# A change to a kernel

A Trainium2 kernel in raw Bass. Each change is traced through the code before it is run; then its result is given, and at the end why.

## The inputs

From the reference program:

~~~python
D_MODEL = 1024
BATCH = 1
SEQ = 1024
DEPTH = 1
DEC_BATCH = 8
DEC_SEQ = 4
PAST_LEN = 512
PAGE_SIZE = 128
CONV_W = D_MODEL // 4
POOL_W = D_MODEL // 4
N_HEADS = 8
HEAD_DIM = (D_MODEL - CONV_W - POOL_W) // N_HEADS
NSA_W = N_HEADS * HEAD_DIM
KV_HEADS = 2
GQA_GROUP = N_HEADS // KV_HEADS
KV_W = KV_HEADS * HEAD_DIM
CONV_WIDTH = 31
CONV_BUF = CONV_WIDTH - 1
POOL_WINDOWS = (2, 4, 8, 16)
POOL_GROUP_W = POOL_W // len(POOL_WINDOWS)
POOL_BUF = max(POOL_WINDOWS) - 1
CMP_STRIDE = 16
CMP_BLOCK = 2 * CMP_STRIDE
SLC_BLOCK = 64
SLC_TOPK = 16
WINDOW = 512
Q_BLOCK = 128
NUM_BUCKETS = 32
MAX_DISTANCE = 128
D_FF = -(-(8 * D_MODEL) // (3 * 256)) * 256
EPS = 1e-6
NEG = -1e30
FORCE = 1e4
OFF_POOL = 2 * CONV_W
OFF_Q = OFF_POOL + POOL_W
OFF_KV = OFF_Q + NSA_W
OFF_GATE = OFF_KV + 6 * KV_W
IN_W = OFF_GATE + 3 * N_HEADS
kernel_name = 'hybrid_conv_pool_nsa_decoder_step'
~~~

The reference program's inputs, by name, type and shape:

~~~text
x_prompt: float32 [1, 1024, 1024]
x_sample: float32 [8, 4, 1024]
cache_cmp_kv: float32 [1, 40, 128, 2, 2, 64]
cache_slc_kv: float32 [1, 40, 128, 2, 2, 64]
cache_win_kv: float32 [1, 8, 512, 2, 2, 64]
state_conv: float32 [1, 8, 30, 256]
state_pool: float32 [1, 8, 15, 256]
page_table: int32 [8, 4]
rel_bias: float32 [32, 8]
norm1: float32 [1, 1024]
w_in: float32 [1, 1024, 2072]
conv_dw: float32 [1, 31, 256]
conv_b: float32 [1, 256]
conv_ln_g: float32 [1, 256]
conv_ln_b: float32 [1, 256]
pool_w: float32 [1, 4, 64, 64]
pool_scale: float32 [1, 256]
cmp_pe_k: float32 [1, 32, 64]
cmp_wk: float32 [1, 32, 64, 64]
cmp_pe_v: float32 [1, 32, 64]
cmp_wv: float32 [1, 32, 64, 64]
w_out: float32 [1, 1024, 1024]
norm2: float32 [1, 1024]
w_gu: float32 [1, 1024, 5632]
w_down: float32 [1, 2816, 1024]
final_norm: float32 [1024]
~~~

## The kernel

This version passes the check below. Parts that the changes do not touch are left out, as marked.

~~~python
import math
from contextlib import ExitStack
import numpy as np
import concourse.bass as bass
from concourse import mybir
F32 = mybir.dt.float32
F32R = mybir.dt.float32r
I32 = mybir.dt.int32
ALU = mybir.AluOpType
ACT = mybir.ActivationFunctionType
AX = mybir.AxisListType.X
P = 128
D = 1024
T = 1024
NB, NS = 8, 4
TS = NB * NS
TT = T + TS
NT = T // P
KD = D // P
PAST, PAGE = 512, 128
NPG = PAST // PAGE
CONV_W, POOL_W, NH, HD, KVH = 256, 256, 8, 64, 2
GQ = NH // KVH
# ... lines 24 to 26 left out
STRIDE, CBLK, WINDOW = 16, 32, 512
NCMP = T // STRIDE - 1
# ... lines 29 to 31 left out
EPS, NEG = 1e-6, -1e30
OFF_POOL, OFF_Q = 2 * CONV_W, 2 * CONV_W + POOL_W
OFF_KV = OFF_Q + NH * HD
KVC = 6 * KVH * HD
KVG = KVC + 3 * NH
# ... lines 37 to 43 left out
NF = KF // FT
# ... lines 45 to 50 left out
C_ID, C_OH, C_MN, C_MW, C_MC = 0, 128, 416, 480, 484
C_GM, C_VA, C_IW, C_FX, C_SEL, C_END = 612, 636, 637, 639, 669, 925
# ... lines 53 to 58 stand in the diff
    big = e + (np.log(np.maximum(n, 1).astype(np.float32) / e) / math.log(MAXD / e) * (BUCKETS - e)).astype(np.int32)
    return np.where(n < e, n, np.minimum(big, BUCKETS - 1))
# ... lines 61 to 69 left out
def constants():
# ... lines 71 to 90 left out
        for br in range(3):
# ... lines 92 to 97 left out
    tri = np.where(np.arange(P)[:, None] >= np.arange(P)[None, :], NEG, 0).astype(np.float32)
# ... lines 99 to 101 left out
SJOBS = [(G, br) for G in range(2) for br in range(3)]
NSJ = len(SJOBS)
def s_width(j):
    return P if SJOBS[j][1] == 0 else PAST + TS
def s_groups(j):
# ... lines 107 to 139 stand in the diff
NZ = len(ZTILES) + GQ
EARLY_CP = 3
def turn_units():
    keys = [("cp", b, kv) for b in range(EARLY_CP) for kv in range(2)]
# ... lines 144 to 146 left out
    for j in range(-2, NSJ):
        if j + 2 < NSJ and SJOBS[j + 2][1] > 0:
            keys += [("kp", j + 2, b) for b in range(4)]
        if j >= 0:
            keys += [("P", j, k) for k in range(len(s_groups(j)))]
# ... lines 152 to 164 stand in the diff
        def sem(name):
            return ctx.enter_context(nc.semaphore(name))
        def sb(name, shape, at=ctx, dt=F32):
            return at.enter_context(nc.sbuf_tensor(name, shape, dt))
# ... lines 169 to 172 left out
        bank = [t[:, 512 * k:512 * k + 512] for t in (psA, psB, psC, psD) for k in range(2)]
        scores = [psA, psB]
        cpk = sb("cpk", [P, C_END])
        avg = sb("avg", [P, P])
        featT = sb("featT", [P, KD, TT])
# ... lines 178 to 183 stand in the diff
        posk = small[:, 37:39]
        sums = [small[:, 41:45], small[:, 45:49]]
        rec = [small[:, 49:53], small[:, 60:64]]
# ... lines 187 to 189 left out
        kvtok = sb("kvtok", [P, NT + 1, KVG], mid)
        qT = sb("qT", [P, GQ, TT], mid)
        keysT = sb("keysT", [P, 2, T], mid)
        knewT = sb("knewT", [P, 2, TS], mid)
        btab = sb("btab", [P, NH, 256], mid)
        ctab = sb("ctab", [P, NH, CMPN], mid)
        stab = sb("stab", [P, 320], mid)
        tri = sb("tri", [P, P], mid)
# ... lines 198 to 228 left out
        lastT = stin[0:32, :, :]
        early.close()
# ... lines 231 to 238 stand in the diff
        kcT = sb("kcT", [P, KC_N - 1], late)
        vcT = sb("vcT", [P, KC_N - 1], late)
        vctok = sb("vctok", [P, 3, P], late)
        probT = [probTb[:, k, :] for k in range(NPT)]
# ... lines 243 to 250 left out
        WP = (64, T, 5 * P)
        wide = sb("wide", [P, 2, GQ, WP[1]], late2)
        narrow = sb("narrow", [P, 2 * GQ * (WP[2] + WP[0])], late2)
        sprob = [narrow[:, WP[2] * k:WP[2] * k + WP[2]] for k in range(2)]
# ... lines 255 to 268 stand in the diff
            return pages[:, 4 * pj + b] if pj < 2 else \
                wide[:, pj - 2, b, :].rearrange("p (n c) -> p n c", n=NPG)
# ... lines 271 to 292 left out
        names = (
            "const_in table_in gain_in x_in0 x_in1 x_in2 x_in3 x_in4 x_in5 x_in6 x_in7 x_in8 state_in w_in0 w_in1 w_in2 kvw_in chan_in poolw_in "
            "tri_in table_mm table_ev fvec_ev fvec_out btab_in tsel_done prep "
            "sq_done ms_done rstd_done xn_done turn_x evac_xa evac_xd state_turn state_ev "
            "z_mm sig_done glu_done zc_done kv_mm kv_ev gates_done valid_done last_out "
# ... lines 298 to 304 stand in the diff
        s = {n: sem(n) for n in names}
        cpage = [sem(f"cmp_page{b}") for b in range(NB)]
        block = ctx.enter_context(nc.Block())
# ... lines 308 to 313 stand in the diff
            parts = []
            if at < T:
                n = min(w, T - at)
                parts.append((0, n, t[:, c, start + at:start + at + n]))
# ... lines 318 to 320 left out
        def half(w, par):
# ... lines 322 to 338 left out
        def _(sp):
# ... lines 340 to 411 left out
            sp.wait_ge(s["late_zero"], 2)
            def load_cmpw(q):
                kv, l0 = q // 4, 8 * (q % 4)
                if q >= 3:
                    sp.wait_ge(s["cmpw_used"], q - 2)
# ... lines 417 to 420 left out
            def load_pages(pj):
                G, br = pj // 2, 1 + pj % 2
                if pj == 2:
                    sp.wait_ge(s["cmpw_used"], 8)
                for b in range(4):
                    slot = page_slot(pj, b)
                    if pj < 2:
                        sp.wait_ge(s["turn_fill"], UNIT[("cp", 4 * pj + b, 1)] + 1)
# ... lines 429 to 438 left out
            for q in range(3, 8):
# ... lines 440 to 453 stand in the diff
                slot = raw(m, m % 2)
                cols = slice(P * m, P * m + P)
                sp.dma_start(slot[:, 0:4, :], A["w_out"][0, 0:512, cols].rearrange("(k p) n -> p k n", p=P)
                             ).then_inc(s[f"raw_in{m % 2}"], 16)
                for g in range(KVH):
                    rows = 512 + GQ * HD * g
                    sp.dma_start(slot[HD * g:HD * g + HD, 4:8, :], A["w_out"][0, rows:rows + GQ * HD, cols].rearrange(
                        "(r d) n -> d r n", d=HD)).then_inc(s[f"raw_in{m % 2}"], 16)
# ... lines 462 to 473 left out
            sp.dma_start(gB[:, :], A["final_norm"][None, :].to_broadcast([P, D])).then_inc(s["gain3_in"], 16)
# ... lines 475 to 483 left out
        def _(pe):
# ... lines 485 to 538 left out
            for m in range(1, NZ):
# ... lines 540 to 548 left out
                if m == 7:
# ... lines 550 to 554 left out
                    for c in range(2):
                        turn_tile(bank[7][0:TS, P * c:P * c + P], newcols[:, c, :], P)
                        mm = turn_tile(bank[7][0:TS, 256 + P * c:256 + P * c + P], newcols[:, 2 + c, :], P)
                    mm.then_inc(s["last_turn"], 1)
            nturn = [0]
            def turn(key, parts, first=None):
                u = UNIT[key]
# ... lines 562 to 568 stand in the diff
                mm.then_inc(s["turn_fill"], 1)
# ... lines 570 to 572 left out
            def channel_mean(src, done):
                for n, (at, w) in enumerate(lnchunks):
                    for c in range(2):
                        mm = pe.matmul(bank[4 + n][:, 0:w], avg[:, :], src(c, at, w), start=(c == 0), stop=(c == 1))
                mm.then_inc(s[done], 1)
# ... lines 578 to 581 left out
            for i in range(NT + 1):
# ... lines 583 to 585 left out
                for hf in range(2):
                    for k in range(KD):
                        mm = pe.matmul(bank[2 * (i % 2) + hf][0:n, 0:hk], featT[:, k, P * i:P * i + n],
                                       kvw[:, k, hk * hf:hk * hf + hk], start=(k == 0), stop=(k == KD - 1))
                mm.then_inc(s["kv_mm"], 1)
# ... lines 591 to 663 left out
            def values(j, k):
# ... lines 665 to 668 left out
                pe.wait_ge(s["turn_drain"], UNIT[("P", j, k)] + 1)
                if br == 0:
                    mm = pe.matmul(o[:, 0:P], pt[:, 0:P], vctok[:, 1 + i, :], start=True, stop=True)
                else:
                    for b in range(4):
                        r = slice(32 * b, 32 * b + 32)
                        ob = o[r, P * br:P * br + P]
                        if k == 0:
                            slot = page_slot(2 * i + br - 1, b)
                            for x in range(NPG):
                                mm = pe.matmul(ob, pt[:, P * x + 32 * b:P * x + 32 * b + 32], slot[:, x, P:2 * P],
                                               start=(x == 0), stop=False)
                        else:
                            c = 256 * br + P
                            mm = pe.matmul(ob, pt[0:TS, 32 * b:32 * b + 32], kvtok[0:TS, NT, c:c + P],
                                           start=False, stop=True)
                mm.then_inc(s["probT_used"], 1)
            def turn_out(o):
                pe.wait_ge(s["out_done"], 1 + o)
                turn(("o", o), [(0, P, osmp[o])])
            pend = []
            for j in range(-2, NSJ):
# ... lines 691 to 694 left out
                pe.wait_ge(s["exp_done"], j + 1)
                for k, grp in enumerate(s_groups(j)):
# ... lines 697 to 699 left out
                    pend.append((j, k))
                if j == 3:
                    turn_out(0)
            values(*pend.pop())
# ... lines 704 to 748 stand in the diff
            p_values(*pend.pop())
            def unit_chunk(par, nk, mH, mL, n, ready):
                at, cw = chunks[n]
                for k in range(nk):
                    ready(n, k)
                    for wt, mv in ((wH, mH), (wH, mL), (wL, mH)):
                        mm = pe.matmul(bank[3 * par + n][:, 0:cw], wt[:, par, k, :], mv[:, k, at:at + cw],
                                       start=(k == 0 and mv is mH and wt is wH), stop=(k == nk - 1 and wt is wL))
                if n == 2:
                    mm.then_inc(s["unit_mm"], 1)
# ... lines 759 to 763 left out
            def turn_back(u0, srcT, m):
                for q in range(3):
# ... lines 766 to 768 left out
                    for x in range(3):
                        i = 3 * q + x
                        n = tile_rows(i)
                        mm = turn_tile(bank[6 + q0[0] % 2][0:n, P * x:P * x + P], srcT[:, P * i:P * i + n], P)
# ... lines 773 to 779 stand in the diff
                         lambda n, k: pe.wait_ge(s["mixL_done"], k + 1) if m == n == 0 else None)
# ... lines 781 to 807 left out
            def dn(f, w):
                last = not isinstance(f, int) or f < NF - 1
# ... lines 810 to 830 left out
        def _(sc_):
# ... lines 832 to 873 left out
            def drain(key, copies):
                u = UNIT[key]
                assert u == nturn[0]
                nturn[0] += 1
                sc_.wait_ge(s["turn_fill"], u + 1)
                for dst, srcfn in copies:
                    op = sc_.copy(dst, srcfn(bank[4 + u % 2]))
                op.then_inc(s["turn_drain"], 1)
# ... lines 882 to 914 left out
            for c in range(2):
                sc_.wait_ge(s["pool_mm"], c + 1)
                for n, (at, w) in enumerate(chunks):
                    op = sc_.activation(featT[:, 2 + c, at:at + w], bank[POOL_BANKS[c][n]][:, 0:w], ACT.Copy,
                                        scale=pscale[:, c:c + 1])
                op.then_inc(s["mix_done"], 1)
            sc_.activation(kvtok[:, 0:NT, KVC:KVG], kvtok[:, 0:NT, KVC:KVG], ACT.Sigmoid).then_inc(s["gates_done"], 1)
            sc_.activation(kvtok[0:TS, NT, KVC:KVG], kvtok[0:TS, NT, KVC:KVG], ACT.Sigmoid).then_inc(s["gates_done"], 1)
            for w in range(2):
                drain(("knew", w), [(knewT[:, w, :], lambda b: b[:, 0:TS])])
            for ty in range(4):
                for hf in range(2):
                    dst = (ckT[:, NB * PAST:], cvT[:, NB * PAST:], keysT[:, 0], keysT[:, 1])[ty]
                    drain(("kT", ty, hf), [(dst[:, 512 * hf:512 * hf + 512], lambda b: b)])
            for kv in range(2):
# ... lines 930 to 936 stand in the diff
                for b_ in range(4):
                    kb = KUNIT[("kp", j, b_)]
                    if kb >= 2:
                        sc_.wait_ge(s["keys_used"], kb - 1)
                    drain(("kp", j, b_), [(kpT[kb % 2], lambda b: b)])
            def drain_prob(j, k):
                pu = PUNIT[("P", j, k)]
                if pu >= NPT:
                    sc_.wait_ge(s["probT_used"], pu - NPT + 1)
                grp = s_groups(j)[k]
                n, w = grp[0][1], P * len(grp)
                drain(("P", j, k), [(probT[pu % NPT][0:n, 0:w], lambda b: b[0:n, 0:w])])
            def expo(j):
                G, br = SJOBS[j]
                sc_.wait_ge(s["score_in"], j + 1)
                if j >= 2:
                    sc_.wait_ge(s["turn_fill"], UNIT[("P", j - 2, len(s_groups(j - 2)) - 1)] + 1)
                sc_.activation(sprob[j % 2][:, 0:s_width(j)], scores[j % 2][:, 0:s_width(j)], ACT.Exp,
                               bias=nmax[:, j % 4:j % 4 + 1], accum_out=sums[G][:, br:br + 1]).then_inc(s["exp_done"], 1)
            def drain_out(o):
                copies = []
                for g in range(KVH):
                    gp = slice(HD * g, HD * g + HD)
# ... lines 960 to 962 left out
                drain(("o", o), copies)
            for j in range(-2, NSJ):
# ... lines 965 to 970 left out
                for k in range(len(s_groups(j))):
                    drain_prob(j, k)
                    if k == 0 and j + 1 < NSJ:
                        expo(j + 1)
                if j == 3:
# ... lines 976 to 1021 stand in the diff
                if at:
                    sc_.wait_ge(s["sq3"], at)
                sc_.activation(sqb2[base - 1][0:n, :], xt[0:n, i, :], ACT.Square, accum_out=stat[0:n, i:i + 1]
                               ).then_inc(s["sq3"], 1)
            sqb2 = [aH_sq, sqb]
# ... lines 1027 to 1033 stand in the diff
                    round_w(m + 1, (m + 1) % 2, KD)
                sc_.wait_ge(s["unit_mm"], m + 1)
# ... lines 1036 to 1052 left out
            def gu(f, w):
                par = gu_par[0] % 2
                gu_par[0] += 1
                for x in range(2 * FT):
# ... lines 1057 to 1060 left out
                    for n in range(3):
# ... lines 1062 to 1065 left out
                        else:
                            sc_.wait_ge(s["hid_done"], F * 3 + (n + 1))
                            at, cw = chunks[n]
                            sc_.copy(aH[:, par, x // 2, at:at + cw], hid[:, n, :]).then_inc(s["aH_done"], 1)
# ... lines 1070 to 1083 left out
        def _(dve):
# ... lines 1085 to 1173 left out
            dve.wait_ge(s["dve"], chain[0])
            dve.engine_nop().then_inc(s["conv_done"], 1)
# ... lines 1176 to 1186 left out
            for c in range(2):
                dve.tensor_tensor(yc[:, c, :], yc[:, c, :], ystd, ALU.mult).then_inc(s["norm_done"], 1)
# ... lines 1189 to 1202 left out
            dve.tensor_scalar(kvtok[:, 0, KVC:KVC + NH], kvtok[:, 0, KVC:KVC + NH], cpk[:, C_VA:C_VA + 1], None, ALU.mult
                              ).then_inc(s["valid_done"], 1)
            for kv, dst in ((0, kcT), (1, vcT)):
                dve.wait_ge(s["cmpw_used"], 4 * (kv + 1))
# ... lines 1207 to 1212 stand in the diff
            for G in range(2):
                link(dve.tensor_tensor(gjunk[:, 24 * G:24 * G + 24], bank[2 + G][:, 0:24], cpk[:, C_GM:C_GM + 24], ALU.mult))
                op = dve.tensor_reduce(sgate[:, 3 * G:3 * G + 3], gjunk[:, 24 * G:24 * G + 24].rearrange(
                    "p (a h) -> p a h", h=NH), AX, ALU.add)
            op.then_inc(s["gate_ev"], 1)
            dve.wait_ge(s["gate_ev"], 1)
            dve.wait_ge(s["btab_in"], 16)
            dve.wait_ge(s["tri_in"], 16)
            def biased_max(job, sc, w, adds):
                dve.wait_ge(s["score_mm"], job + 1)
                for at, tab in adds:
                    n = tab.free_size()
                    op = dve.tensor_tensor(sc[:, at:at + n], sc[:, at:at + n], tab, ALU.add)
                link(op)
                if job >= 4:
                    dve.wait_ge(s["exp_done"], job - 3)
                dve.tensor_reduce(nmax[:, job % 4:job % 4 + 1], sc[:, 0:w], AX, ALU.max, negate=True
                                  ).then_inc(s["score_in"], 1)
            def s_biased_max(j):
                G, br = SJOBS[j]
                if br == 0:
                    adds = [(0, stab[:, 192:320])]
                else:
                    adds = [(384, stab[:, 0:128]), (512, stab[:, 128 + 32 * G:160 + 32 * G])]
# ... lines 1237 to 1239 left out
            def finish(G):
                su, rc, o, dst = sums[G][:, 0:3], rec[G][:, 0:3], bank[6 + G], osmp[G]
                dve.wait_ge(s["exp_done"], 3 * G + 3)
                link(dve.reciprocal(rc, su))
                link(dve.tensor_tensor(rc, rc, sgate[:, 3 * G:3 * G + 3], ALU.mult))
                dve.wait_ge(s["probT_used"], PUNIT[("P", 3 * G + 2, 1)] + 1)
                link(dve.tensor_scalar(dst, o[:, 0:P], rc[:, 0:1], None, ALU.mult))
                link(dve.scalar_tensor_tensor(out=dst, in0=o[:, P:2 * P], scalar=rc[:, 1:2], in1=dst, op0=ALU.mult, op1=ALU.add))
                dve.scalar_tensor_tensor(out=dst, in0=o[:, 2 * P:3 * P], scalar=rc[:, 2:3], in1=dst, op0=ALU.mult,
                                         op1=ALU.add).then_inc(s["out_done"], 1)
# ... lines 1250 to 1253 left out
                    finish(0)
            finish(1)
# ... lines 1256 to 1298 stand in the diff
                cols = slice(P * m, P * m + P)
                for q in range(3):
# ... lines 1301 to 1374 left out
        def _(pool):
# ... lines 1376 to 1401 left out
            pool.dma_start(scratch.ap(), fvec[:, None, :].to_broadcast([NH, P, BAND])).then_inc(s["fvec_out"], 16)
# ... lines 1403 to 1418 left out
            for c in range(2):
# ... lines 1420 to 1423 left out
                if c == 0:
                    pool.tensor_tensor(b[hi, 3:], a[hi, 3:], a[hi, 1:-2], ALU.add).then_inc(s["pairsum"], 1)
# ... lines 1426 to 1432 left out
                else:
                    plink(pool.tensor_tensor(b[:, 3:], a[:, 3:], a[:, 1:-2], ALU.add))
                    plink(pool.tensor_tensor(a[:, 7:], b[:, 7:], b[:, 3:-4], ALU.add))
                    pool.tensor_tensor(b[hi, 15:], a[hi, 15:], a[hi, 7:-8], ALU.add).then_inc(s["pairsum"], 1)
            pool.wait_ge(s["pairsum"], 2)
            pool.memset(qbd[:, :, :], 0.0).then_inc(s["late_zero"], 1)
            pool.wait_ge(s["kv_mm"], NT + 1)
            pool.wait_ge(s["pool_mm"], 2)
            pool.memset(cmpw[:, :, :, :], 0.0).then_inc(s["late_zero"], 1)
            pool.wait_ge(s["late_zero"], 2)
            for g in range(KVH):
                gp = slice(HD * g, HD * g + HD)
                for G in range(2):
                    for b_ in range(4):
                        dst = qbd[gp, G, 32 * b_ + 16 * g:32 * b_ + 16 * g + 16].rearrange("p (r t) -> p r t", t=NS)
                        at = T + 16 * G + NS * b_
                        op = pool.tensor_copy(dst, qT[gp, :, at:at + NS])
            op.then_inc(s["qbd_done"], 1)
            pool.wait_ge(s["kv_ev"], NT + 1)
            for br, name in ((0, "cmp"), (1, "slc")):
                store(out[f"new_{name}_prompt"].rearrange("(i p) n -> p i n", p=P), kvtok[:, 0:NT, 256 * br:256 * br + 256])
                store(out[f"new_{name}_sample"], kvtok[0:TS, NT, 256 * br:256 * br + 256])
            store(out["new_win_prompt"].rearrange("(i p) n -> p i n", p=P), kvtok[:, NT - WINDOW // P:NT, 512:768])
# ... lines 1456 to 1484 stand in the diff
            pool.memset(yT[:, :, :], 0.0).then_inc(s["y_add"], 1)
            rstds("ms3", "rstd3", NT + 1)
STORES = 3 + 4 + 1 + NB
# ... lines 1488 to 1515 left out
~~~

## The check

Each version is built for the chip and then run in the instruction-level simulator with its race detector on. The run must end, and the outputs must be finite and agree with the reference within bounds. A version can fail by a data race, a semaphore race, a deadlock, NaN or inf, wrong values, a read of memory that it has not written, or a refusal by the build. The simulator fills memory that was never written with NaN and refuses most reads of bytes that still belong to an earlier tile.

## Change 1, to the kernel above

~~~diff
--- before.py
+++ after.py
@@ -53,6 +53,7 @@
 CMPN = 15
 KC_L = NB * PAST + TT
 KC_N = KC_L // STRIDE - 1
+QS_AT = 224000
 def bucket(n):
     n = np.asarray(n)
     e = BUCKETS // 2
@@ -107,33 +108,39 @@
     w = s_width(j)
     cols = [(c, min(P, w - c)) for c in range(0, w, P)]
     return [cols[k:k + 4] for k in range(0, len(cols), 4)]
-ORDER = [(0, 1), (0, 0), (0, 2), (1, 1), (1, 0), (1, 2)]
+BOTH = 2
+ORDER = [(0, 1), (0, 2), (BOTH, 0), (1, 1), (1, 2)]
+NORD = len(ORDER)
 GROUPS = [(i, g, br) for i in range(NT) for g, br in ORDER]
 NG = len(GROUPS)
 LAG = 3
-PSETS = 6
+PSETS = NORD
 def g_width(n):
     i, _, br = GROUPS[n]
     return 8 * i + 7 if br == 0 else P * (i + 1) if br == 1 else P * min(i + 1, 5)
 def g_tiles(n):
-    return [(c, min(P, g_width(n) - c)) for c in range(0, g_width(n), P)]
+    return [0] if GROUPS[n][2] == 0 else list(range(0, g_width(n), P))
+JOBS = [(n, r) for n in range(NG) for r in range(GQ if GROUPS[n][2] else 1)]
+JOB = {x: k for k, x in enumerate(JOBS)}
+NJ = len(JOBS)
+LASTJOB = {n: k for k, (n, _) in enumerate(JOBS)}
+DENSE = {n: k for k, n in enumerate([n for n in range(NG) if GROUPS[n][2]])}
 def steps():
     for n in range(NG + LAG):
         old = n - LAG
         tiles = g_tiles(old) if old >= 0 else []
         for r in range(GQ):
-            yield (n, r) if n < NG else None, [(old, x) for x in range(len(tiles)) if x * GQ // len(tiles) == r]
+            yield n, r, (n, r) in JOB, [(old, x) for x in range(len(tiles)) if x * GQ // len(tiles) == r]
 def score_places():
     places, last, at = [], [0] * 4, 0
-    for n in range(NG):
+    for k, (n, r) in enumerate(JOBS):
         wide = g_width(n) > 512
-        for r in range(GQ):
-            at += at % 2 if wide else 0
-            mine = [at % 4, at % 4 + 1] if wide else [at % 4]
-            places.append((at % 4, max(last[b] for b in mine)))
-            at += len(mine)
-            for b in mine:
-                last[b] = GQ * n + r + 1
+        at += at % 2 if wide else 0
+        mine = [at % 4, at % 4 + 1] if wide else [at % 4]
+        places.append((at % 4, max(last[b] for b in mine)))
+        at += len(mine)
+        for b in mine:
+            last[b] = k + 1
     return places
 PLACES = score_places()
 ZTILES = [CONV_W, 0, CONV_W + P, P, OFF_POOL, OFF_POOL + P]
@@ -152,13 +159,19 @@
             if j == 3:
                 keys.append(("o", 0))
     keys.append(("o", 1))
-    for _, tiles in steps():
+    for _, _, _, tiles in steps():
         keys += [("t",) + x for x in tiles]
     return {k: n for n, k in enumerate(keys)}
 UNIT = turn_units()
 PUNIT = {k: n for n, k in enumerate([k for k in UNIT if k[0] in "Pt"])}
 KUNIT = {k: n for n, k in enumerate([k for k in UNIT if k[0] == "kp"])}
 NPT = 3
+DRAIN_D = [k for k in UNIT if k[0] == "t" and PUNIT[k] % 3 == 2]
+DRAINED_D = {k: n + 1 for n, k in enumerate(DRAIN_D)}
+DRAINED_A = {k: n + 1 for n, k in enumerate([k for k in UNIT if k not in DRAINED_D])}
+KEY = list(UNIT)
+OUT_AFTER = {(i, g): max(u for k, u in PUNIT.items() if k[0] == "t" and GROUPS[k[1]] in ((i, BOTH, 0), (i, g, 2)))
+             for i in range(NT) for g in range(KVH)}
 def build(nc, A, out):
     ctx = ExitStack()
     with ctx:
@@ -178,6 +191,12 @@
         gB = sb("gB", [P, D])
         small = sb("small", [P, 64])
         nmax = sb("nmax", [P, 4])
+        qS = nc.alloc_sbuf_tensor_at("qS", [P, KVH, GQ, P], F32R, offset=QS_AT)
+        kcBD = nc.alloc_sbuf_tensor_at("kcBD", [P, P], F32, offset=QS_AT + 4096)
+        small2 = nc.alloc_sbuf_tensor_at("small2", [P, 64], F32, offset=QS_AT + 4096 + 512)
+        psums = [small2[:, 4 * k:4 * k + 4] for k in range(4)]
+        precs = [small2[:, 16 + 4 * k:20 + 4 * k] for k in range(4)]
+        cmax, csum, crec = small2[:, 32:40], small2[:, 40:48], small2[:, 48:56]
         mhalf, epsc = small[:, 0:1], small[:, 1:2]
         stat, ms, rstd = small[:, 2:11], small[:, 11:20], small[:, 20:29]
         convb, lng, lnb, pscale = (small[:, 29 + 2 * k:31 + 2 * k] for k in range(4))
@@ -231,8 +250,7 @@
         late = ExitStack()
         split = ExitStack()
         kH = sb("kH", [P, 2, KVH, T], split, F32R)
-        kL = sb("kL", [P, 2, T], split, F32R)
-        qS = sb("qS", [P, 2, KVH, GQ, P], split, F32R)
+        kL = sb("kL", [P, 2, KVH, T], split, F32R)
         split.close()
         pages = sb("pages", [P, 8, NPG, 256], late)
         probTb = sb("probTb", [P, NPT, 512], late)
@@ -255,14 +273,18 @@
         kpT = [narrow[:, 2 * WP[2] + 512 * k:2 * WP[2] + 512 * k + 512] for k in range(2)]
         osmp = [narrow[:, 2 * WP[2] + 1024 + P * k:2 * WP[2] + 1024 + P * k + P] for k in range(2)]
         gjunk = narrow[:, 2 * WP[2] + 1280:2 * WP[2] + 1328]
+        pcmp = narrow[:, 2 * GQ * WP[2]:2 * GQ * WP[2] + GQ * P].rearrange("p (r g n) -> p r g n", r=GQ, g=KVH)
+        vcBD = vctok[:, 0, :]
         def prob(n, r):
             _, k, br = GROUPS[n]
             if br == 1:
                 return wide[:, k, r, :]
-            at = (0 if br == 2 else 2 * GQ * WP[2]) + (GQ * k + r) * WP[br]
+            at = (GQ * k + r) * WP[br]
             return narrow[:, at:at + WP[br]]
         def p_scores(n, r):
-            b, w = PLACES[GQ * n + r][0], g_width(n)
+            b, w = PLACES[JOB[n, r]][0], g_width(n)
+            if GROUPS[n][2] == 0:
+                return bank[b]
             at = 512 * (b % 2) if w <= 512 else 512 - w // 2
             return scores[b // 2][:, at:at + w]
         def page_slot(pj, b):
@@ -298,7 +320,7 @@
             "dve pool pairsum pool_d conv_done mean_mm yc_done sq2_done var_mm std_done norm_done "
             "mix_done pool_mm newcols_done last_turn last_ev stores pzero "
             "late_zero turn_fill turn_drain page_in0 page_in1 page_in2 page_in3 cmpw_in0 cmpw_in1 cmpw_in2 cmpw_used cmp_ev posr_in "
-            "gate_mm gate_ev qbd_done score_mm score_in exp_done probT_used keys_used out_done rec_done scaled o_ev tile_split "
+            "gate_mm gate_ev qbd_done score_mm score_in exp_done sum_read cmp_scaled turn_drain_d probT_used keys_used out_done rec_done scaled o_ev k_split q_split prob_zero "
             "x2_in mixH_done mixL_done raw_in0 raw_in1 wH_done wL_done unit_mm back_ev back_turn x_add "
             "sq3 ms3 rstd3 xn3 turn3 evac3a evac3d silu_done hid_done aH_done aL_done y_add gain2_in gain3_in "
             "y_done y_out").split()
@@ -308,6 +330,11 @@
         chunks = [(NCH * n, NCH) for n in range(3)]
         lnchunks = [(0, 512), (512, 512), (T, TS)]
         POOL_BANKS = ((0, 1, 2), (3, 6, 7))
+        def wait_drained(eng, key):
+            if key in DRAINED_D:
+                eng.wait_ge(s["turn_drain_d"], DRAINED_D[key])
+            else:
+                eng.wait_ge(s["turn_drain"], DRAINED_A[key])
         def smp(t, L, ext, lo, n):
             return t[:, L:].rearrange("p (b g) -> p b g", g=ext)[:, :, lo:lo + n]
         def ext_cols(t, c, at, w, start, ext, lo):
@@ -440,14 +467,14 @@
                 load_cmpw(q)
             for pj in range(1, 4):
                 load_pages(pj)
-            sp.wait_ge(s["score_mm"], NSJ + GQ * NG)
+            sp.wait_ge(s["score_mm"], NSJ + NJ)
             def raw(w, par):
                 if not (isinstance(w, int) and w < 2):
                     sp.wait_ge(s["wL_done"], w - 1)
                 return wraw[:, par]
             for m in range(KD):
                 if m == 2:
-                    sp.wait_ge(s["o_ev"], NT)
+                    sp.wait_ge(s["o_ev"], 2 * NT)
                     for i in range(NT + 1):
                         load_x(xt[:, i, :], i).then_inc(s["x2_in"], 16)
                     sp.dma_start(gB[:, :], A["norm2"].to_broadcast([P, D])).then_inc(s["gain2_in"], 16)
@@ -562,7 +589,7 @@
                 assert u == nturn[0]
                 nturn[0] += 1
                 if u >= 2:
-                    pe.wait_ge(s["turn_drain"], u - 1)
+                    wait_drained(pe, KEY[u - 2])
                 for at, n, srcap in parts:
                     m = srcap.free_size()
                     mm = turn_tile(bank[4 + u % 2][0:m, at:at + n], srcap, n)
@@ -704,45 +731,51 @@
             turn_out(1)
             def p_score(n, r):
                 i, g, br = GROUPS[n]
-                pe.wait_ge(s["exp_done"], NSJ + PLACES[GQ * n + r][1])
-                sc, w, gp = p_scores(n, r), g_width(n), slice(HD * g, HD * g + HD)
+                pe.wait_ge(s["exp_done"], NSJ + PLACES[JOB[n, r]][1])
+                sc, w = p_scores(n, r), g_width(n)
                 if br == 0:
-                    mm = pe.matmul(sc[:, 0:w], qT[gp, r, P * i:P * i + P], kcT[gp, NB * 32:NB * 32 + w], start=True, stop=True)
+                    for q in range(GQ):
+                        mm = pe.matmul(sc[:, P * q:P * q + P], qT[:, q, P * i:P * i + P], kcBD[:, :], start=True, stop=True)
                 else:
-                    if n % 6 == 0 and r == 0:
-                        pe.wait_ge(s["tile_split"], i + 1)
+                    if br == 1 and r == 0:
+                        pe.wait_ge(s["k_split"], i + 1)
+                        pe.wait_ge(s["q_split"], 2 * i + g + 1)
                     k0 = 0 if br == 1 else P * (i + 1) - w
                     half_w = w if w <= 512 else w // 2
                     for c in range(0, w, half_w):
                         cols = slice(k0 + c, k0 + c + half_w)
-                        pe.matmul(sc[:, c:c + half_w], qS[:, i % 2, g, r, :], kH[:, br - 1, g, cols], start=True, stop=False)
-                        mm = pe.matmul(sc[:, c:c + half_w], qS[gp, i % 2, g, r, :], kL[gp, br - 1, cols],
-                                       start=False, stop=True)
+                        pe.matmul(sc[:, c:c + half_w], qS[:, g, r, :], kH[:, br - 1, g, cols], start=True, stop=False)
+                        mm = pe.matmul(sc[:, c:c + half_w], qS[:, g, r, :], kL[:, br - 1, g, cols], start=False, stop=True)
                 mm.then_inc(s["score_mm"], 1)
             def p_values(n, x):
                 i, g, br = GROUPS[n]
-                c, m = g_tiles(n)[x]
-                pe.wait_ge(s["turn_drain"], UNIT[("t", n, x)] + 1)
-                mine = [k for k, (h, _) in enumerate(ORDER) if h == g]
-                if x == 0 and n % 6 == 0 and i >= 2:
-                    pe.wait_ge(s["o_ev"], i - 1)
+                pt = probT[PUNIT[("t", n, x)] % NPT]
+                wait_drained(pe, ("t", n, x))
+                if x == 0 and i >= 1:
+                    if br == 1 and g == 0:
+                        pe.wait_ge(s["o_ev"], 2 * i - 1)
+                    elif br == 0:
+                        pe.wait_ge(s["o_ev"], 2 * i)
                 if br == 0:
-                    v = vctok[0:m, 0, HD * g:HD * g + HD]
+                    pe.matmul(bank[6], vcBD, pt, start=False, stop=True)
+                    mm = pe.matmul(bank[7], vcBD, pt, start=True, stop=False)
                 else:
-                    kt = c // P if br == 1 else i + 1 - g_width(n) // P + c // P
-                    vc = 256 * br + P + HD * g
-                    v = kvtok[:, kt, vc:vc + HD]
-                mm = pe.matmul(bank[6 + i % 2][HD * g:HD * g + HD, :], v, probT[PUNIT[("t", n, x)] % NPT][0:m, :],
-                               start=(x == 0 and mine[0] == n % 6), stop=(x == len(g_tiles(n)) - 1 and mine[-1] == n % 6))
+                    kt = x if br == 1 else i + 1 - g_width(n) // P + x
+                    vc = 256 * br + P
+                    mm = pe.matmul(bank[6 + g], kvtok[:, kt, vc:vc + P], pt, start=(br == 1 and g == 0 and x == 0),
+                                   stop=(br == 2 and g == 1 and x == len(g_tiles(n)) - 1))
                 mm.then_inc(s["probT_used"], 1)
-            for scored, tiles in steps():
+            for m, r, scored, tiles in steps():
                 if scored:
-                    p_score(*scored)
+                    p_score(m, r)
                 for n, x in tiles:
-                    if x == 0:
-                        pe.wait_ge(s["scaled"], GQ * (n + 1))
-                    c, m = g_tiles(n)[x]
-                    turn(("t", n, x), [(P * r, P, prob(n, r)[:, c:c + m]) for r in range(GQ)])
+                    if n in DENSE:
+                        if x == 0:
+                            pe.wait_ge(s["scaled"], GQ * (DENSE[n] + 1))
+                        turn(("t", n, x), [(P * r, P, prob(n, r)[:, P * x:P * x + P]) for r in range(GQ)])
+                    else:
+                        pe.wait_ge(s["cmp_scaled"], GROUPS[n][0] + 1)
+                        turn(("t", n, x), [(P * r, P, pcmp[:, r].rearrange("p g n -> p (g n)")) for r in range(GQ)])
                     if pend:
                         p_values(*pend.pop())
                     pend.append((n, x))
@@ -773,7 +806,7 @@
                     q0[0] += 1
                     mm.then_inc(s["back_turn"], 1)
             q0 = [0]
-            pe.wait_ge(s["exp_done"], NSJ + GQ * NG)
+            pe.wait_ge(s["exp_done"], NSJ + NJ)
             for m in range(KD + 1):
                 if m < KD:
                     unit(m, m % 2, KD, fH, fL, lambda n: pe.wait_ge(s["back_ev"], m - 1) if m >= 2 and n == 0 else None,
@@ -930,7 +963,9 @@
                 drain(("pe", kv), [((cvT if kv else ckT)[:, KC_L - 32:KC_L], lambda b: b[:, 0:32])])
             for b_ in range(EARLY_CP, NB):
                 drain_pages(b_)
-            drain(("vc", 0), [(vctok[0:NCMP, 0, :], lambda b: b[0:NCMP, 0:P])])
+            sc_.wait_ge(s["late_zero"], 2)
+            drain(("vc", 0), [(vcBD[HD * g:HD * g + NCMP, HD * g:HD * g + HD], lambda b, g=g: b[0:NCMP, HD * g:HD * g + HD])
+                              for g in range(KVH)])
             for G in range(2):
                 drain(("vc", 1 + G), [(vctok[:, 1 + G, :], lambda b: b[:, 0:P])])
             def drain_keys(j):
@@ -976,46 +1011,56 @@
                     drain_out(0)
             drain_out(1)
             def p_exp(n, r):
-                job = NSJ + GQ * n + r
+                job = NSJ + JOB[n, r]
                 w = g_width(n)
                 sc_.wait_ge(s["score_in"], job + 1)
                 if n >= PSETS:
                     old = n - PSETS
                     sc_.wait_ge(s["turn_fill"], UNIT[("t", old, len(g_tiles(old)) - 1)] + 1)
-                if r == 0 and n >= 2:
-                    sc_.wait_ge(s["rec_done"], n - 1)
-                elif r == 0:
+                elif n == 0 and r == 0:
                     sc_.wait_ge(s["out_done"], 2)
+                if n not in DENSE:
+                    if n < PSETS:
+                        sc_.wait_ge(s["prob_zero"], 1)
+                    sc_.activation(pcmp[:, :, :, 0:w].rearrange("p r g n -> p (r g) n"),
+                                   p_scores(n, r).rearrange("p (x n) -> p x n", n=HD)[:, :, 0:w], ACT.Exp
+                                   ).then_inc(s["exp_done"], 1)
+                    return
+                q = DENSE[n]
+                if r == 0 and q >= 4:
+                    sc_.wait_ge(s["sum_read"], q - 3)
                 sc_.activation(prob(n, r)[:, 0:w], p_scores(n, r)[:, 0:w], ACT.Exp,
-                               bias=nmax[:, job % 4:job % 4 + 1], accum_out=sums[n % 2][:, r:r + 1]).then_inc(s["exp_done"], 1)
-            def out_tile(i):
-                last = [k for k in PUNIT if k[0] == "t" and GROUPS[k[1]][0] == i][-1]
-                sc_.wait_ge(s["probT_used"], PUNIT[last] + 1)
-                sc_.copy(featT[:, 4:8, P * i:P * i + P], bank[6 + i % 2].rearrange("p (r t) -> p r t", r=GQ)
+                               bias=nmax[:, job % 4:job % 4 + 1], accum_out=psums[q % 4][:, r:r + 1]).then_inc(s["exp_done"], 1)
+            def out_half(i, g):
+                gp = slice(HD * g, HD * g + HD)
+                sc_.wait_ge(s["probT_used"], OUT_AFTER[i, g] + 1)
+                sc_.copy(featT[gp, 4:8, P * i:P * i + P], bank[6 + g][gp, :].rearrange("p (r t) -> p r t", r=GQ)
                          ).then_inc(s["o_ev"], 1)
             def round_w(w, par, nk):
                 sc_.wait_ge(s[f"raw_in{par}"], half(w, par) * 48 + 48)
                 if not (isinstance(w, int) and w < 2):
                     sc_.wait_ge(s["unit_mm"], w - 1)
                 sc_.copy(wH[:, par, 0:nk, :], wraw[:, par, 0:nk, :]).then_inc(s["wH_done"], 1)
-            late_exp, done_tile = None, 0
-            for scored, tiles in steps():
+            late_exp = None
+            for m, r, scored, tiles in steps():
                 if late_exp:
                     p_exp(*late_exp)
-                late_exp = scored
+                late_exp = (m, r) if scored else None
                 for n, x in tiles:
-                    i = GROUPS[n][0]
                     if (n, x) == (NG - 2, 0):
                         for w in range(2):
                             round_w(w, w, KD)
-                    if i > done_tile and (x >= 1 or n != 6 * i):
-                        out_tile(done_tile)
-                        done_tile += 1
-                    pu = PUNIT[("t", n, x)]
-                    m = g_tiles(n)[x][1]
-                    sc_.wait_ge(s["probT_used"], pu - NPT + 1)
-                    drain(("t", n, x), [(probT[pu % NPT][0:m, :], lambda b: b[0:m, :])])
-            out_tile(NT - 1)
+                    key = ("t", n, x)
+                    pu = PUNIT[key]
+                    if key not in DRAINED_D:
+                        sc_.wait_ge(s["probT_used"], pu - NPT + 1)
+                        drain(key, [(probT[pu % NPT], lambda b: b)])
+                    else:
+                        nturn[0] += 1
+                    for o, last in OUT_AFTER.items():
+                        if last == pu - 1:
+                            out_half(*o)
+            out_half(NT - 1, 1)
             def square(base, i):
                 n = tile_rows(i)
                 at = (NT + 1) * (base - 1) + i
@@ -1027,7 +1072,7 @@
             sc_.wait_ge(s["stores"], 16 * STORES)
             for k in range(KD):
                 if k == 4:
-                    sc_.wait_ge(s["o_ev"], NT)
+                    sc_.wait_ge(s["o_ev"], 2 * NT)
                 sc_.copy(fH[:, k, :], featT[:, k, :]).then_inc(s["mixH_done"], 1)
             for m in range(KD):
                 if m >= 1:
@@ -1207,6 +1252,11 @@
                 if kv == 0:
                     dve.wait_ge(s["late_zero"], 2)
                 link(dve.tensor_copy(posk[:, kv:kv + 1], bank[kv][:, KC_N - 1:KC_N]))
+                if kv == 0:
+                    for g in range(KVH):
+                        gp = slice(HD * g, HD * g + HD)
+                        dve.tensor_scalar(kcBD[gp, HD * g:HD * g + NCMP], bank[kv][gp, NB * 32:NB * 32 + NCMP],
+                                          posk[gp, kv:kv + 1], None, ALU.add)
                 dve.tensor_scalar(dst[:, :], bank[kv][:, 0:KC_N - 1], posk[:, kv:kv + 1], None, ALU.add
                                   ).then_inc(s["cmp_ev"], 1)
             dve.wait_ge(s["gate_mm"], 1)
@@ -1256,43 +1306,71 @@
             def p_biased_max(n, r):
                 i, g, br = GROUPS[n]
                 w, h = g_width(n), GQ * g + r
-                if br == 0:
-                    m = min(w, CMPN)
-                    adds = [(w - m, ctab[:, h, CMPN - m:])]
-                else:
-                    m = min(w, 256)
-                    adds = [(w - m, btab[:, h, 256 - m:])]
-                    if br == 2 and i >= 4:
-                        adds.append((0, tri[:, :]))
-                biased_max(NSJ + GQ * n + r, p_scores(n, r), w, adds)
-            def scale(n, r):
+                m = min(w, 256)
+                adds = [(w - m, btab[:, h, 256 - m:])]
+                if br == 2 and i >= 4:
+                    adds.append((0, tri[:, :]))
+                biased_max(NSJ + JOB[n, r], p_scores(n, r), w, adds)
+            def c_center(n):
+                w = g_width(n)
+                m = min(w, CMPN)
+                sc = p_scores(n, 0).rearrange("p (r g n) -> p r g n", r=GQ, g=KVH)
+                flat = p_scores(n, 0).rearrange("p (x n) -> p x n", n=HD)[:, :, 0:w]
+                dve.wait_ge(s["score_mm"], NSJ + JOB[n, 0] + 1)
+                for g in range(KVH):
+                    op = dve.tensor_tensor(sc[:, :, g, w - m:w], sc[:, :, g, w - m:w], ctab[:, GQ * g:GQ * g + GQ, CMPN - m:],
+                                           ALU.add)
+                link2(op)
+                link2(dve.tensor_reduce(cmax, flat, AX, ALU.max, negate=True))
+                dve.tensor_tensor(flat, flat, cmax[:, :, None].to_broadcast([P, 2 * GQ, w]), ALU.add).then_inc(s["score_in"], 1)
+            def c_scale(n):
+                i, w = GROUPS[n][0], g_width(n)
+                flat = pcmp[:, :, :, 0:w].rearrange("p r g n -> p (r g) n")
+                dve.wait_ge(s["exp_done"], NSJ + LASTJOB[n] + 1)
+                link2(dve.tensor_reduce(csum, flat, AX, ALU.add))
+                link2(dve.reciprocal(crec, csum))
+                gate = kvtok[:, i, KVC:KVC + NH].rearrange("p (g r) -> p r g", g=KVH)
+                rg = crec.rearrange("p (r g) -> p r g", g=KVH)
+                link2(dve.tensor_tensor(rg, rg, gate, ALU.mult))
+                dve.tensor_tensor(flat, flat, crec[:, :, None].to_broadcast([P, 2 * GQ, w]), ALU.mult
+                                  ).then_inc(s["cmp_scaled"], 1)
+            def weigh(n):
                 i, g, br = GROUPS[n]
-                rc = rec[n % 2]
-                if r == 0:
-                    dve.wait_ge(s["exp_done"], NSJ + GQ * (n + 1))
-                    chain[0] += 1
-                    dve.reciprocal(rc, sums[n % 2]).then_inc(s["rec_done"], 1)
-                    dve.wait_ge(s["rec_done"], n + 1)
-                    c = KVC + NH * br + GQ * g
-                    link2(dve.tensor_tensor(rc, rc, kvtok[:, i, c:c + GQ], ALU.mult))
-                w = g_width(n)
-                p = prob(n, r)[:, 0:w]
-                dve.tensor_scalar(p, p, rc[:, r:r + 1], None, ALU.mult).then_inc(s["scaled"], 1)
+                q = DENSE[n]
+                rc = precs[q % 4]
+                dve.wait_ge(s["exp_done"], NSJ + LASTJOB[n] + 1)
+                if q >= 4:
+                    dve.wait_ge(s["scaled"], GQ * (q - 3))
+                dve.reciprocal(rc, psums[q % 4]).then_inc(s["sum_read"], 1)
+                dve.wait_ge(s["sum_read"], q + 1)
+                c = KVC + NH * br + GQ * g
+                dve.tensor_tensor(rc, rc, kvtok[:, i, c:c + GQ], ALU.mult).then_inc(s["rec_done"], 1)
+            def turn_copy(key):
+                pu = PUNIT[key]
+                dve.wait_ge(s["turn_fill"], UNIT[key] + 1)
+                dve.wait_ge(s["probT_used"], pu - NPT + 1)
+                dve.tensor_copy(probT[pu % NPT], bank[4 + UNIT[key] % 2]).then_inc(s["turn_drain_d"], 1)
             def link2(op):
+                chain[0] += 1
                 op.then_inc(s["dve"], 1)
                 dve.wait_ge(s["dve"], chain[0])
             def rest_w(w, par, nk):
                 dve.wait_ge(s["wH_done"], w + 1)
                 dve.tensor_tensor(wL[:, par, 0:nk, :], wraw[:, par, 0:nk, :], wH[:, par, 0:nk, :].bitcast(F32), ALU.subtract
                                   ).then_inc(s["wL_done"], 1)
-            for scored, _ in steps():
-                if scored:
-                    p_biased_max(*scored)
-                    n, r = scored
-                if scored and n >= 1:
-                    scale(n - 1, r)
-            for r in range(GQ):
-                scale(NG - 1, r)
+            for m, r, scored, tiles in steps():
+                if scored and m in DENSE:
+                    p_biased_max(m, r)
+                elif scored:
+                    c_center(m)
+                if r == 2 and 1 <= m <= NG:
+                    if m - 1 in DENSE:
+                        weigh(m - 1)
+                    else:
+                        c_scale(m - 1)
+                for n, x in tiles:
+                    if ("t", n, x) in DRAINED_D:
+                        turn_copy(("t", n, x))
             for w in range(2):
                 rest_w(w, w, KD)
             def add_back(u0, m, par):
@@ -1456,29 +1534,54 @@
             for b_ in range(NB):
                 store(out["new_win_sample"][b_, WINDOW - NS:], kvtok[NS * b_:NS * b_ + NS, NT, 512:768])
             assert nst[0] == STORES
+            pool.wait_ge(s["qbd_done"], 1)
+            pool.wait_ge(s["cmpw_used"], 8)
+            pool.memset(pcmp, 0.0).then_inc(s["prob_zero"], 1)
             pool.wait_ge(s["probT_used"], PUNIT[("P", 2, 1)] + 1)
-            pool.wait_ge(s["turn_drain"], UNIT[("kT", 3, 1)] + 1)
+            wait_drained(pool, ("kT", 3, 1))
             count = [step[0]]
             def in_turn(op):
                 count[0] += 1
                 op.then_inc(s["pool"], 1)
                 pool.wait_ge(s["pool"], count[0])
-            for i in range(NT):
+            def split_keys(i):
+                cols = slice(P * i, P * i + P)
                 for g in range(KVH):
                     gp, other = slice(HD * g, HD * g + HD), slice(HD * (1 - g), HD * (1 - g) + HD)
-                    cols = slice(P * i, P * i + P)
                     in_turn(pool.tensor_copy(kH[gp, :, g, cols], keysT[gp, :, cols]))
                     in_turn(pool.tensor_copy(kH[other, :, g, cols], keysT[gp, :, cols]))
-                    in_turn(pool.tensor_tensor(kL[gp, :, cols], keysT[gp, :, cols], kH[gp, :, g, cols].bitcast(F32),
-                                               ALU.subtract))
-                if i >= 2:
-                    pool.wait_ge(s["score_mm"], NSJ + GQ * 6 * (i - 1))
                 for g in range(KVH):
                     gp, other = slice(HD * g, HD * g + HD), slice(HD * (1 - g), HD * (1 - g) + HD)
-                    q = qT[gp, :, P * i:P * i + P]
-                    in_turn(pool.tensor_copy(qS[gp, i % 2, g, :, :], q))
-                    in_turn(pool.tensor_tensor(qS[other, i % 2, g, :, :], q, qS[gp, i % 2, g, :, :].bitcast(F32), ALU.subtract))
-                pool.engine_nop().then_inc(s["tile_split"], 1)
+                    for half in (gp, other):
+                        op = pool.tensor_tensor(kL[half, :, g, cols], keysT[gp, :, cols], kH[gp, :, g, cols].bitcast(F32),
+                                                ALU.subtract)
+                        in_turn(op)
+                pool.engine_nop().then_inc(s["k_split"], 1)
+            def split_queries(i, g):
+                gp, other = slice(HD * g, HD * g + HD), slice(HD * (1 - g), HD * (1 - g) + HD)
+                q = qT[gp, :, P * i:P * i + P]
+                if i:
+                    pool.wait_ge(s["score_mm"], NSJ + LASTJOB[GROUPS.index((i - 1, g, 2))] + 1)
+                in_turn(pool.tensor_copy(qS[gp, g, :, :], q))
+                in_turn(pool.tensor_tensor(qS[other, g, :, :], q, qS[gp, g, :, :].bitcast(F32), ALU.subtract))
+                pool.engine_nop().then_inc(s["q_split"], 1)
+            split_keys(0)
+            split_queries(0, 0)
+            split_queries(0, 1)
+            for n, (i, g, br) in enumerate(GROUPS):
+                if n in DENSE:
+                    q, w = DENSE[n], g_width(n)
+                    pool.wait_ge(s["rec_done"], q + 1)
+                    for r in range(GQ):
+                        p = prob(n, r)[:, 0:w]
+                        pool.tensor_scalar(p, p, precs[q % 4][:, r:r + 1], None, ALU.mult).then_inc(s["scaled"], 1)
+                if (g, br) == (0, 1) and i + 1 < NT:
+                    split_keys(i + 1)
+                elif (g, br) == (0, 2):
+                    if i + 1 < NT:
+                        split_queries(i + 1, 0)
+                elif (g, br) == (1, 2) and i + 1 < NT:
+                    split_queries(i + 1, 1)
             rstds("ms3", "rstd3", 0)
             pool.wait_ge(s["mixL_done"], KD)
             pool.wait_ge(s["sq3"], NT + 1)
~~~

### Trace

1. Hunks in order.
- Constants: `QS_AT = 224000`.
- Schedule: `ORDER` shrinks to five groups with one merged compression group `(BOTH, 0)`; `JOBS`, `DENSE`, `LASTJOB`, `PLACES` follow it.
- Turn units: split into `DRAIN_D` (Vector) and the rest (Scalar); `OUT_AFTER` is added.
- Allocations at fixed offsets: `qS`, `kcBD` [128,128], `small2`. `kL` gets a g dimension.
- Views: `pcmp` in `narrow`; `vcBD = vctok[:, 0, :]`.
- Semaphores: `sum_read`, `cmp_scaled`, `turn_drain_d`, `k_split`, `q_split`, `prob_zero` are new; `tile_split` goes.
- SP: waits for `NSJ + NJ` and `2 * NT`.
- PE: the drain wait, `p_score`, `p_values` and the turn loop change.
- Scalar: the `vc` drain goes into two diagonal blocks; `p_exp`, `out_half` and the drains change.
- Vector: `kcBD` diagonal writes; `c_center`, `c_scale`, `weigh`, `turn_copy`.
- Pool: memset of `pcmp`, `split_keys`, `split_queries`, and the scaling.

2. Fixed allocations. `qS` takes 2*4*128*4 = 4096 bytes, to 228096. `kcBD` takes 512, to 228608. `small2` takes 256, to 228864. The active partition ends at 229376, so these lie inside it. The Trainium skill (SBUF) describes a 16 KiB descriptor scratch, but the printed lines do not show where the builder puts it. No refusal follows from printed lines.

3. Counts. Per tile there are four dense groups of four jobs plus one compression job, 17 in all. NJ = 136 and NG = 40. `steps()` still yields r = 0..3 for a compression group, but only (2, 0) is in `JOB`. PE, Scalar and Vector all use the same `scored` flag, so job numbers agree. For n = 2, `JOB` is 8 and `LASTJOB[2]` is 8. For n = 3, jobs are 9..12. For n = 39, the last is 135. The final waits `NSJ + NJ` match.

4. Could the score banks collide? Compression has `g_width` at most 63, so it is narrow and takes one bank. Four [128,128] matmuls fill its 512 columns. `PLACES` gives the last user's job plus one, and PE waits for that `exp_done`. Each job raises `exp_done` once, including the compression branch before its `return`. Closed by `pe.wait_ge(s["exp_done"], NSJ + PLACES[JOB[n, r]][1])`.

5. Pool key and query splitting. Tile 0 is split first, giving k_split 1 and q_split 2. At n = 0, Pool waits for rec_done 1, which `weigh(0)` raises at m = 1, r = 2. That needs scores of groups 0 and 1 only, whose query half is already split. `split_keys(1)` and `split_queries(1, 0)` follow before n = 2. `split_queries(1, 1)` comes after n = 4, whose `weigh` sits at m = 5, r = 2. Group 5 is (1, 0, 1) and asks q_split 3, already raised. Group 8 asks for 4, reached after n = 4. No cycle. Overwriting `qS` is guarded by the score_mm of the last job on that g.

6. Accumulation banks. Bank 6 starts at (0, 1), x = 0, and continues through (0, 2). The compression group adds to it with start False, stop True. Bank 7 starts at compression and continues through (1, 1), (1, 2). For i = 1, bank 6 waits for o_ev 1 and bank 7 for 2; for i = 7, for 13 and 14. `out_half(i, 0)` waits past both the (0, 2) and compression units; `out_half(i, 1)` waits past (1, 2). The first_mm rule of the Trainium skill (PSUM) holds, with one open group per bank. Dense V has 128 columns, so both halves are written, and only `gp` is copied out.

7. Turn drains. Units with PUNIT % 3 == 2 use probT slot 2 and are copied by Vector; the rest by Scalar. Bank reuse at u waits for unit u - 2 on the right semaphore through `wait_drained`. Slot reuse waits for `probT_used` pu - 2 on both engines. Scalar skips Vector's keys but advances `nturn`. The counts stay paired.

8. Statistics. `psums[q % 4]` is rewritten at q >= 4 after sum_read q - 3, which is raised by the reciprocal of q - 4. `precs[q % 4]` is rewritten after scaled GQ*(q - 3), covering group q - 4. For q = 4 these are 1 and 4. The gate product is ordered by `sum_read`, and Pool waits for `rec_done`. `link2` now counts itself, and the old manual count was removed with `scale`. Closed.

9. `pcmp` begins at 8*640 = 5120 of `narrow` and takes 4*128 = 512, exactly the 8*64 tail. For i = 0, exp writes w = 7 of each 64 columns; the turn reads all 64. Who writes the other 57? `pool.memset(pcmp, 0.0)` does, before `prob_zero`, and Scalar waits for it at n = 2. Reuse at n = 7 waits for group 2's turn fill. This one has its zeros.

10. The same question for `kcBD`. PE reads `kcBD[:, :]`, all 128 rows and 128 columns. Its only writer is Vector's `kcBD[gp, HD * g:HD * g + NCMP]`: g = 0 writes rows 0..63, columns 0..62; g = 1 writes rows 64..127, columns 64..126. Rows 64..127 of columns 0..62, rows 0..63 of columns 64..126, and columns 63 and 127 have no writer. Is there a memset? The whole diff adds one memset, that of `pcmp`. The printed `late_zero` increments belong to `qbd` and `cmpw`. An omitted unchanged line cannot use the new name `kcBD`, and no printed tensor reaches its fixed bytes.

11. Follow it. At n = 2, r = 0, output column 0 of each 128 sums qT rows 0..127 against kcBD[0..127, 0]. Rows 64..127 hold the simulator's NaN fill. Even a zero query would leave NaN, and qT is dense in both halves anyway. So all score columns 0..62 and 64..126 are NaN. `c_center` takes their max, exp gives NaN, and `pcmp` carries NaN to probT and into banks 6 and 7. Every prompt output row is touched.

12. `vcBD` has the same gap. The Scalar drain writes rows 0..62, columns 0..63, and rows 64..126, columns 64..127. The new wait for `late_zero` 2 looks like it guards a zeroing, yet none is printed for `vctok`. Some omitted line could touch `vctok`, so less is certain there. Old bytes from a closed region would mix the heads.

13. Weighing. Schedule, semaphores, banks and space show no fault. The certain one is the missing zeroing of `kcBD`, met at the first compression score, group 2. It is a read of unwritten bytes whose visible effect is NaN in the scores and then in the outputs. The forecast is NaN, with a report as an unwritten read the nearest alternative.

Verdict before the run: it produces NaN or inf (chance of passing: 6 in 100).

### Result

The version read memory that it had not written, or went out of bounds.

~~~text
RuntimeError: Attempt to read data for sbuf tensor kcBD_50 (id: 13) accessed memory that's partially uninitialized
~~~

## Trying a fix

Step 10 found this fault: the message's `kcBD_50` is `kcBD`, whose "partially uninitialized" bytes are the unwritten parts that step lists. A repair can zero them before PE reads `kcBD`; a memset that also covers the blocks goes before the diagonal writes. Step 12's `vcBD` gap needs the same; the patch puts it after `cmpw_used` 8 and signals it to Scalar.

~~~diff
--- before.py
+++ after.py
@@ -964,5 +964,5 @@
             for b_ in range(EARLY_CP, NB):
                 drain_pages(b_)
-            sc_.wait_ge(s["late_zero"], 2)
+            sc_.wait_ge(s["late_zero"], 3)
             drain(("vc", 0), [(vcBD[HD * g:HD * g + NCMP, HD * g:HD * g + HD], lambda b, g=g: b[0:NCMP, HD * g:HD * g + HD])
                               for g in range(KVH)])
@@ -1517,4 +1517,5 @@
             pool.wait_ge(s["kv_mm"], NT + 1)
             pool.wait_ge(s["pool_mm"], 2)
+            pool.memset(kcBD[:, :], 0.0)
             pool.memset(cmpw[:, :, :, :], 0.0).then_inc(s["late_zero"], 1)
             pool.wait_ge(s["late_zero"], 2)
@@ -1537,4 +1538,5 @@
             pool.wait_ge(s["qbd_done"], 1)
             pool.wait_ge(s["cmpw_used"], 8)
+            pool.memset(vcBD, 0.0).then_inc(s["late_zero"], 1)
             pool.memset(pcmp, 0.0).then_inc(s["prob_zero"], 1)
             pool.wait_ge(s["probT_used"], PUNIT[("P", 2, 1)] + 1)
~~~

Vector waits for `late_zero` 2, which follows the `kcBD` memset on Pool, so the diagonal writes land on zeros. The third increment comes after Pool's own wait for 2, and Scalar counts it before filling `vcBD`. Pool's `cmpw_used` 8 precedes the `vc` turns, so no cycle appears. The risks are an earlier owner of `vctok`'s bytes in left-out lines and a later fault that the stop hid; a pass is the likelier end. Chance of passing: 80 in 100.

The patched version failed with a data race.

~~~text
RaceCondition: Serialization hazard (Pool instruction with Q7 core 4 reading SBUF partitions 64-79 then Pool instruction with Q7 core 0 reading SBUF partitions 64-79): the earlier instruction is Pool instruction #145 and engine Pool is only synchronized with Pool instructions through #137 when the current instruction issues; two Q7 cores both reading, or both writing, the same 16 SBUF partitions at the same time can corrupt data and hang the Pool engine (seen on trn2 hardware). Make the Pool engine wait for the earlier instruction's completion before it issues the current one.
Earlier instruction:
[cut]
~~~

### A second try, on top of the first

The unwritten read is gone; the run now stops at a second fault it hid. The message sets Pool #145, whose core 4 reads partitions 64-79, against a later Pool instruction whose core 0 reads them, with Pool synchronized only through #137. Scalings `pool.tensor_scalar(p, p, ...)` start at partition 0, so core 4 serves 64-79. In `split_queries(i + 1, 1)` the first copy starts at 64, giving core 0 those partitions. Groups 3 and 4 issue eight scalings with no wait on their completion before it, which fits 137 to 145; its `score_mm` wait does not cover them. The change's `elif (g, br) == (1, 2)` call brings it. A wait for `scaled` cures it; the other splits start at partition 0 and wait before moving to 64.

~~~diff
--- before.py
+++ after.py
@@ -1584,4 +1584,5 @@
                         split_queries(i + 1, 0)
                 elif (g, br) == (1, 2) and i + 1 < NT:
+                    pool.wait_ge(s["scaled"], GQ * (DENSE[n] + 1))
                     split_queries(i + 1, 1)
             rstds("ms3", "rstd3", 0)
~~~

At n = 4, `DENSE[4]` is 3, so Pool waits for 16, exactly the increments its four dense groups have issued; later tiles add 16 each. Only Pool raises `scaled`, so the wait ends when its own work does and closes no cycle. Every scaling then completes before core 0 reads partitions 64-79. What remains is a further fault in the later compression, weighing or output code, which no run has yet reached the end of. Chance of passing: 80 in 100.

The patched version passed the check.

The run confirms that zeroing `kcBD` and `vcBD` and the `scaled` wait together suffice; the patched version was not run on a chip. The patch cures both faults, giving up the overlap of Pool's scalings with `split_queries(i + 1, 1)`. No run tested the `vcBD` hunk alone. "the other splits start at partition 0" is false of `split_queries(0, 1)`: it starts at 64, safely, after an `in_turn` wait.

## Why change 1 failed

The check refuses a matmul's read of unwritten memory. Before the change, each head's matmul read only its own rows of `qT` and `kcT`, so no zero blocks were needed; Vector, not Pool, scaled the probabilities. On a chip leftover off-diagonal bytes would add the other head's queries times garbage.

The trace in hindsight. The trace found the first fault but not the reported outcome. Step 10 decided it by listing the two diagonal blocks against the full read.

Step 13 is false in "The forecast is NaN": the simulator refused the read itself, which the step named only as "the nearest alternative". Step 11 is false for the same reason where it carries NaN on into `pcmp` and every prompt output row.

Step 13 is also false in "Schedule, semaphores, banks and space show no fault". Step 5 checked `qS` reuse against PE, but not Pool's own scalings against the next split, and the second run stopped there.

Step 7 is false of the `P` units in "are copied by Vector": `DRAIN_D` takes only `t` units, so Scalar also copies the `P` units of slot 2. That slip did not affect the outcome.

The job numbers of step 3 and the `pcmp` offsets of step 9 hold. The build accepted the fixed offsets left open in step 2. The patched version also zeroes `vcBD`, but no run isolates step 12's suspicion.

To carry over. When per-head operands are merged into one block-diagonal operand, check that every part that the matmul reads is written before it, with zeros wherever other bytes would reach a used result, and that a memset that also covers the blocks is ordered before their writes. Forecast the refused read itself, ahead of the NaN it would lead to. When work moves to Pool, check each later Pool instruction that puts another Q7 core on the same 16 partitions for a wait on the earlier one's completion.
